# A change to a kernel

A Trainium2 kernel in Tile. Each change is traced through the code before it is run; then its result is given, and at the end why.

## The inputs

From the reference program:

~~~python
D_MODEL = 1024
BATCH = 1
SEQ = 2048
DEPTH = 1
CONV_WIDTH = 3
CONV_DIM = D_MODEL
CONV_GROUPS = 8
SGU_DIM = D_MODEL
SGU_HEADS = 8
SGU_HEAD_DIM = SGU_DIM // SGU_HEADS
CHUNK = 128
N_BRANCHES = 2
D_FF = 4 * D_MODEL
IN_COLS = 3 * CONV_DIM + 2 * SGU_DIM + N_BRANCHES * D_MODEL
EPS = 1e-6
kernel_name = "hybrid_shortconv_chunked_sgu_block"
SPLIT_POINTS = [
    CONV_DIM,
    2 * CONV_DIM,
    3 * CONV_DIM,
    3 * CONV_DIM + SGU_DIM,
    3 * CONV_DIM + 2 * SGU_DIM,
    3 * CONV_DIM + 2 * SGU_DIM + D_MODEL,
]
_first_inputs = setup_inputs
_narrow_inputs = setup_inputs
~~~

The reference program's inputs, by name, type and shape:

~~~text
x: float32 [1, 2048, 1024]
norm_mix: float32 [1, 1024]
w_in: float32 [1, 1024, 7168]
conv_w: float32 [1, 3, 1024]
sgu_w: float32 [1, 8, 128, 128]
sgu_b: float32 [1, 8, 128]
sgu_ln_g: float32 [1, 1024]
sgu_ln_b: float32 [1, 1024]
w_out: float32 [1, 1024, 1024]
norm_mlp: float32 [1, 1024]
w_ff1: float32 [1, 1024, 4096]
w_ff2: float32 [1, 4096, 1024]
final_norm: float32 [1024]
~~~

## The kernel

This version passes the check below.

~~~python
from contextlib import ExitStack
import concourse.bass as bass
import concourse.tile as tile
from concourse import mybir
from concourse.masks import make_identity
from concourse._compat import with_exitstack
F32 = mybir.dt.float32
F32R = mybir.dt.float32r
BF16 = mybir.dt.bfloat16
AF = mybir.ActivationFunctionType
ALU = mybir.AluOpType
P = 128
D = 1024
KT = D // P
EPS = 1e-6
HB = 512
BLK = 2 * HB
CH = HB // P
WARM = 20
NF = 32
NPAIR = NF // 2
ORDER = "1674253"
GROUP = {"1": "b", "6": "b", "7": "b", "4": "b", "2": "d", "5": "c", "3": "c"}
QUARTER = {"2": (0, 0), "3": (0, 1), "4": (1, 0), "5": (1, 1)}
C_SEG, B_SEG, A_SEG, U_SEG, V_SEG, GA_SEG, GB_SEG = range(7)
G_MIX, G_MLP, G_CONV, G_LN = 0, 1, 2, 5
@with_exitstack
def hybrid_block_kernel(
    ctx: ExitStack,
    tc: tile.TileContext,
    x: bass.AP,
    norm_mix: bass.AP,
    w_in: bass.AP,
    conv_w: bass.AP,
    sgu_w: bass.AP,
    sgu_b: bass.AP,
    sgu_ln_g: bass.AP,
    sgu_ln_b: bass.AP,
    w_out: bass.AP,
    norm_mlp: bass.AP,
    w_ff1: bass.AP,
    w_ff2: bass.AP,
    final_norm: bass.AP,
    out: bass.AP,
):
    nc = tc.nc
    x, out = x[0], out[0]
    w_in, w_out, w_ff1, w_ff2 = w_in[0], w_out[0], w_ff1[0], w_ff2[0]
    S = x.shape[0]
    NBLK = S // BLK
    H = sgu_w.shape[1]
    lo, hi = slice(0, HB), slice(HB, D)
    def pool(name, bufs, **kw):
        return ctx.enter_context(tc.tile_pool(name=name, bufs=bufs, reuse_waits="tile", **kw))
    const = pool("const", 1)
    stat = pool("stat", 12)
    psum = ctx.enter_context(tc.tile_pool(name="psum", bufs=8, space=bass.MemoryType.PSUM))
    hold = pool("hold", 1)
    wunit = pool("wunit", 4)
    rawq = pool("rawq", 9)
    half = pool("half", 8)
    big = pool("big", 12)
    count = [0]
    def nm(s):
        count[0] += 1
        return f"{s}_{count[0]}"
    def slot(dt=F32):
        return big.tile([P, D], dt, tag="big", name=nm("big"))
    def hf(dt=F32):
        return half.tile([P, HB], dt, tag="hf", name=nm("hf"))
    def rq():
        return rawq.tile([P, HB], F32, tag="rq", name=nm("rq"))
    def wtile():
        return wunit.tile([P, 2, HB], F32R, tag="wu", name=nm("wu"))
    def bank():
        return psum.tile([P, HB], F32, tag="ps", name=nm("ps"))
    def small(n):
        return stat.tile([P, n], F32, tag=f"st{n}", name=nm("st"))
    def held(place, dt=F32R):
        shape = [P, 2, CH, HB] if dt == F32R else [P, CH, D]
        return hold.tile(shape, dt, tag=f"hold{place}", name=nm("hold"))
    def add(o, a, b):
        nc.vector.tensor_tensor(o, a, b, ALU.add)
    def sub(o, a, b):
        nc.vector.tensor_tensor(o, a, b, ALU.subtract)
    def mul(o, a, b):
        nc.vector.tensor_tensor(o, a, b, ALU.mult)
    def copy(o, a):
        nc.scalar.activation(o, a, AF.Copy)
    def split(h, l, src):
        copy(h, src)
        sub(l, src, h.bitcast(F32))
    def split_new(src):
        u = wtile()
        split(u[:, 0, :], u[:, 1, :], src)
        return u
    def passes(ps, stat_of, mov_of, first, last, goes_on=False):
        for n, (a, b) in enumerate(((0, 0), (0, 1), (1, 0))):
            nc.tensor.matmul(
                ps,
                lhsT=stat_of(a),
                rhs=mov_of(b),
                start=first and n == 0,
                stop=last and n == 2,
                skip_group_check=goes_on,
            )
    ident = const.tile([P, P], F32, name="ident")
    make_identity(nc, ident)
    mhalf = const.tile([P, 1], F32, name="mhalf")
    nc.gpsimd.memset(mhalf, -0.5)
    junk = const.tile([P, D], BF16, name="junk")
    vecs = const.tile([P, 6 * KT], F32, name="vecs")
    zt = const.tile([P, 2, 2 + BLK], F32, name="zt")
    tails = const.tile([P, KT, 2], F32, name="tails")
    def dram(name, shape):
        return tc.dram_tile(shape, F32, name=name)
    blocks = range(NBLK)
    x1d = [[dram(f"x1d{b}_{i}", [P, D]) for i in range(2 * CH)] for b in blocks]
    h1d = [{p: dram(f"h1d{b}_{p}", [P, CH, HB]) for p in ORDER + "x"} for b in blocks]
    h2d = [{p: dram(f"h2d{b}_{p}", [P, CH, HB]) for p in ORDER} for b in blocks]
    mixd = [[dram(f"mixd{b}_{h}", [P, BLK]) for h in range(H)] for b in blocks]
    md = [{p: dram(f"md{b}_{p}", [P, CH, HB]) for p in ORDER} for b in blocks]
    hidd = [{p: dram(f"hidd{b}_{p}", [P, NPAIR, HB]) for p in ORDER} for b in blocks]
    sgd = [dram(f"sgd{i}", [P, D]) for i in range(3)]
    def vec(row, k):
        return vecs[:, row * KT + k : row * KT + k + 1]
    def load_vecs():
        rows = const.tile([6 * KT, P], F32, name="vec_rows")
        for n, v in ((G_MIX, norm_mix[0]), (G_MLP, norm_mlp[0]), (G_LN, sgu_ln_g[0])):
            nc.sync.dma_start(
                out=rows[n * KT : (n + 1) * KT, :], in_=v.rearrange("(k p) -> k p", p=P)
            )
        nc.sync.dma_start(
            out=rows[G_CONV * KT : (G_CONV + 3) * KT, :],
            in_=conv_w[0].rearrange("w (k p) -> (w k) p", p=P),
        )
        ps = bank()
        nc.tensor.transpose(ps[:, : 6 * KT], rows, ident[: 6 * KT, : 6 * KT])
        nc.vector.tensor_copy(vecs, ps[:, : 6 * KT])
    def rstd_of(ssq):
        v = small(1)
        nc.vector.tensor_scalar(v, ssq, 1.0 / D, EPS, ALU.mult, ALU.add)
        r = small(1)
        nc.gpsimd.tensor_tensor(r, v, mhalf, ALU.pow)
        return r
    def rms_row(t):
        ssq = small(1)
        nc.scalar.activation(junk, t, AF.Square, accum_out=ssq)
        nc.vector.tensor_scalar(t, t, rstd_of(ssq), None, ALU.mult)
    def quarter_jobs(row_of, g_row, dst, first_too=False):
        st = {}
        def begin(i):
            t = slot()
            nc.sync.dma_start(out=t, in_=row_of(i))
            rms_row(t)
            st[i] = t
        def turned(i):
            t, a = st.pop(i), slot()
            for k0 in (0, CH):
                ps = bank()
                for k in range(CH):
                    nc.tensor.transpose(
                        ps[:, k * P : (k + 1) * P], t[:, (k0 + k) * P : (k0 + k + 1) * P], ident
                    )
                g = vecs[:, g_row * KT + k0 : g_row * KT + k0 + CH]
                nc.vector.tensor_tensor(
                    a[:, k0 * P : (k0 + CH) * P].rearrange("p (k t) -> p k t", k=CH),
                    ps.rearrange("p (k t) -> p k t", k=CH),
                    g.unsqueeze(2).to_broadcast([P, CH, P]),
                    ALU.mult,
                )
            st["a", i] = a
        def sums(r):
            a1, a2 = st.pop(("a", r)), st.pop(("a", r + CH))
            a11, a12, a21, a22 = a1[:, lo], a1[:, hi], a2[:, lo], a2[:, hi]
            def sink(p, a):
                nc.gpsimd.dma_start(out=dst[p][:, r, :], in_=a)
            sink("1", a11)
            s1, s2, s3, s4 = hf(), hf(), hf(), hf()
            add(s1, a21, a22)
            sub(s2, s1, a11)
            sink("6", s2)
            sub(s3, a11, a21)
            sink("7", s3)
            sink("4", a22)
            sink("2", a12)
            sink("5", s1)
            sub(s4, a12, s2)
            sink("3", s4)
            if first_too:
                sink("x", a21)
        out = []
        for r in range(CH):
            for i in (r, r + CH):
                out += [lambda i=i: begin(i), lambda i=i: turned(i)]
            out.append(lambda r=r: sums(r))
        return out
    def quarters(hq, src, p, place=None):
        parts = []
        def load():
            for r in range(CH):
                t = rq()
                nc.sync.dma_start(out=t, in_=src[p][:, r, :])
                parts.append(t)
        def prep():
            t = held(place or p)
            for r, part in enumerate(parts):
                tr = slice(r * P, (r + 1) * P)
                split(t[:, 0, :, tr], t[:, 1, :, tr], part.rearrange("p (k t) -> p k t", k=CH))
            hq[p] = t
        return load, prep
    def step(load, prep, run):
        return {"load": load, "prep": prep, "run": run, "before": []}
    def nothing():
        pass
    def bring(s, load, prep):
        f, g = s["load"], s["prep"]
        s["load"] = lambda: (load(), f())
        s["prep"] = lambda: (prep(), g())
    def drive(steps, loads_ahead, prep_ahead):
        nl, npre = 0, 0
        for s, st in enumerate(steps):
            while nl < min(len(steps), s + loads_ahead + 1):
                steps[nl]["load"]()
                nl += 1
            while npre < min(len(steps), s + prep_ahead + 1):
                steps[npre]["prep"]()
                npre += 1
            for f in st["before"]:
                f()
            st["run"]()
    def weight_sums(p, raw, st, keep):
        b11, b12, b21, b22 = raw
        if p == "6":
            sub(b11, b12, b11)
            sub(b12, b22, b12)
        if p == "6" or (p == "4" and not keep):
            t = hf()
            sub(t, b22, b11)
            st["t2"] = t
        if p == "4":
            sub(st["t2"], b21, st["t2"])
        return {
            "1": b11, "6": st.get("t2"), "7": b12, "4": st.get("t2"),
            "2": b21, "5": b11, "3": b22,
        }[p]
    def pair_steps(hq, cols, sink):
        raw, units, st = [], {}, {}
        def load():
            for n in range(2):
                for k in range(2):
                    t = rq()
                    src = cols[n][k * HB : (k + 1) * HB, :]
                    nc.sync.dma_start(
                        out=t.rearrange("p (k c) -> p k c", k=CH),
                        in_=src.rearrange("(k p) c -> p k c", p=P),
                    )
                    raw.append(t)
        def prep(p):
            b11, b21, b12, b22 = raw
            units[p] = split_new(weight_sums(p, (b11, b12, b21, b22), st, True))
        def run(p):
            first = p in "125"
            if first:
                st[GROUP[p]] = bank()
            ps = st[GROUP[p]]
            u, h = units.pop(p), hq[p]
            for k in range(CH):
                passes(
                    ps,
                    lambda a: u[:, a, k * P : (k + 1) * P],
                    lambda b: h[:, b, k, :],
                    first and k == 0,
                    k == CH - 1,
                    not first,
                )
            if p in "167":
                st["s" + p] = hf()
                copy(st["s" + p], ps)
            else:
                m, n = QUARTER[p]
                sink(m, n, ps, {"2": st["s1"], "3": st["s6"], "5": st["s7"], "4": None}[p])
        return {
            p: step(load if p == "1" else nothing, lambda p=p: prep(p), lambda p=p: run(p))
            for p in ORDER
        }
    def stagger(pairs):
        place = {}
        for i, pr in enumerate(pairs):
            for n, p in enumerate(ORDER):
                place[7 * i + 2 * n + 1] = pr[p]
        return [place[k] for k in sorted(place)]
    def plus(t, ps, addend):
        if addend is None:
            return ps
        add(t, ps, addend)
        return t
    sg = {}
    def load_sgu():
        wt = slot()
        w3 = wt.rearrange("p (h s) -> p h s", h=H)
        nc.sync.dma_start(out=w3, in_=sgu_w[0].rearrange("h t s -> t h s"))
        mask = rq()[:, :P]
        nc.gpsimd.memset(mask, 1.0)
        nc.gpsimd.affine_select(
            out=mask,
            in_=mask,
            pattern=[[-1, P]],
            compare_op=ALU.is_ge,
            fill=0.0,
            base=0,
            channel_multiplier=1,
        )
        for h in range(H):
            mul(w3[:, h, :], w3[:, h, :], mask)
        sg["w3"] = w3
    def turn_sgu():
        w3 = sg.pop("w3")
        sg["w"] = []
        for q in range(H // 4):
            t = slot(F32R)
            t4 = t.rearrange("p (h a t) -> p h a t", h=4, a=2)
            ps = bank()
            for i in range(4):
                nc.tensor.transpose(ps[:, i * P : (i + 1) * P], w3[:, 4 * q + i, :], ident)
            ps3 = ps.rearrange("p (h t) -> p h t", h=4)
            copy(t4[:, :, 0, :], ps3)
            sub(t4[:, :, 1, :], ps3, t4[:, :, 0, :].bitcast(F32))
            nc.gpsimd.dma_start(out=sgd[q], in_=t.bitcast(F32))
            sg["w"].append(t)
    def sgu_product(h, parts):
        ps = bank()
        for c in range(2):
            o = ps[:, c * 2 * P : (c + 1) * 2 * P]
            r = sg["w"][(h + c) // 4][:, (h + c) % 4 * 2 * P : ((h + c) % 4 + 1) * 2 * P]
            for n, part in enumerate(parts):
                nc.tensor.matmul(o, lhsT=part(h + c), rhs=r, start=n == 0, stop=n == 1)
        return ps.rearrange("p (c a t) -> p c a t", c=2, a=2)
    def sgu_bias():
        lnb, t = slot(), slot()
        nc.sync.dma_start(out=lnb, in_=sgu_ln_b[0].partition_broadcast(P))
        nc.sync.dma_start(out=t, in_=sgu_b[0].rearrange("h t -> (h t)").partition_broadcast(P))
        bh, bl = slot(F32R), slot(F32R)
        split(bh, bl, lnb)
        parts = [lambda g, v=v: v[:, g * P : (g + 1) * P] for v in (bh, bl)]
        for h in range(0, H, 2):
            p4 = sgu_product(h, parts)
            th = t[:, h * P : (h + 2) * P].rearrange("p (c t) -> p c t", c=2)
            add(th, p4[:, :, 0, :], th)
            add(th, p4[:, :, 1, :], th)
        nc.gpsimd.dma_start(out=sgd[2], in_=t)
        sg["bias"] = t
    def reload_sgu():
        sg["w"] = []
        for q in range(2):
            t = slot(F32R)
            nc.sync.dma_start(out=t.bitcast(F32), in_=sgd[q])
            sg["w"].append(t)
        sg["bias"] = slot()
        nc.sync.dma_start(out=sg["bias"], in_=sgd[2])
    def ln_jobs(blk, m, gv, sums):
        st = {}
        def norm(i):
            t = gv[i]
            mu, nmu, ssq = small(1), small(1), small(1)
            add(mu, sums[:, 2 * i : 2 * i + 1], sums[:, 2 * i + 1 : 2 * i + 2])
            nc.vector.tensor_scalar(nmu, mu, -1.0 / D, None, ALU.mult)
            nc.vector.tensor_scalar(t, t, nmu, None, ALU.add)
            nc.scalar.activation(junk, t, AF.Square, accum_out=ssq)
            nc.vector.tensor_scalar(t, t, rstd_of(ssq), None, ALU.mult)
            vh, vl = slot(F32R), slot(F32R)
            split(vh, vl, t)
            gv[i] = None
            st[i] = (vh, vl)
        def mix(i, q):
            vh, vl = st[i]
            t = hf()
            t3 = t.rearrange("p (h t) -> p h t", h=4)
            for c in (0, 2):
                h = 4 * q + c
                parts = [lambda g, v=v: v[:, g * P : (g + 1) * P] for v in (vh, vl)]
                p4 = sgu_product(h, parts)
                for e in range(2):
                    g, o = vec(G_LN, h + e), t3[:, c + e, :]
                    b = sg["bias"][:, (h + e) * P : (h + e + 1) * P]
                    nc.vector.scalar_tensor_tensor(o, p4[:, e, 1, :], g, b, ALU.mult, ALU.add)
                    nc.vector.scalar_tensor_tensor(o, p4[:, e, 0, :], g, o, ALU.mult, ALU.add)
                    c0 = m * HB + i * P
                    nc.gpsimd.dma_start(out=mixd[blk][h + e][:, c0 : c0 + P], in_=o)
            if q == 1:
                st.pop(i)
        jobs = []
        for i in range(CH):
            jobs += [lambda i=i: norm(i), nothing, lambda i=i: mix(i, 0), lambda i=i: mix(i, 1)]
        return jobs
    def v_steps(blk, hq, done):
        steps = []
        for m in range(2):
            st = {}
            for h in range(2):
                for k in range(KT):
                    def load(k=k, h=h, r=[]):
                        t = rq()
                        c0 = V_SEG * D + h * HB
                        nc.sync.dma_start(out=t, in_=w_in[k * P : (k + 1) * P, c0 : c0 + HB])
                        return t
                    box = {}
                    def prep(box=box):
                        box["u"] = split_new(box.pop("raw"))
                    def run(m=m, h=h, k=k, box=box, st=st):
                        if h == 0 and k == 0:
                            st["gv"], st["sums"] = [None] * CH, small(2 * CH)
                        if k == 0:
                            st["banks"] = [bank() for _ in range(CH)]
                        u = box.pop("u")
                        a_of = hq[("12", "x4")[m][k // CH]]
                        for i in range(CH):
                            passes(
                                st["banks"][i],
                                lambda a: a_of[:, a, k % CH, i * P : (i + 1) * P],
                                lambda b: u[:, b, :],
                                k == 0,
                                k == KT - 1,
                            )
                        if k < KT - 1:
                            return
                        for i in range(CH):
                            if h == 0:
                                st["gv"][i] = slot()
                            nc.scalar.activation(
                                st["gv"][i][:, h * HB : (h + 1) * HB],
                                st["banks"][i],
                                AF.Gelu_apprx_tanh,
                                accum_out=st["sums"][:, 2 * i + h : 2 * i + h + 1],
                            )
                        if h == 1:
                            done(m, st["gv"], st["sums"])
                    steps.append(
                        step(lambda f=load, box=box: box.update(raw=f()), prep, run)
                    )
        return steps
    def in_steps(blk, hq):
        pairs = []
        for j in range(CH):
            st = {}
            def tok(m):
                return slice(m * HB, (m + 1) * HB)
            def ztok(m):
                return slice(2 + m * HB, 2 + (m + 1) * HB)
            def start(j=j, st=st):
                st["cs"] = [slot() for _ in range(2)]
                for n in range(2):
                    if blk == 0:
                        nc.gpsimd.memset(zt[:, n, 0:2], 0.0)
                    else:
                        nc.gpsimd.tensor_copy(zt[:, n, 0:2], tails[:, j + CH * n, :])
            def c_sink(m, n, ps, a, st=st):
                o = st["cs"][n][:, tok(m)]
                if a is None:
                    copy(o, ps)
                else:
                    add(o, ps, a)
            def a_sink(m, n, ps, a, j=j, st=st):
                z, c = zt[:, n, ztok(m)], st["cs"][n][:, tok(m)]
                mul(z, plus(z, ps, a), c)
                if (m, n) == QUARTER[ORDER[-1]]:
                    st.pop("cs")
                    st["y"] = [slot() for _ in range(2)]
                    for e in range(2):
                        y, k = st["y"][e], j + CH * e
                        nc.scalar.activation(
                            y, zt[:, e, 0:BLK], AF.Copy, scale=vec(G_CONV, k)
                        )
                        for w in (1, 2):
                            nc.vector.scalar_tensor_tensor(
                                y, zt[:, e, w : w + BLK], vec(G_CONV + w, k), y, ALU.mult, ALU.add
                            )
                        if blk + 1 < NBLK:
                            nc.gpsimd.tensor_copy(tails[:, k, :], zt[:, e, BLK : BLK + 2])
            def b_sink(m, n, ps, a, st=st):
                y = st["y"][n][:, tok(m)]
                mul(y, y, plus(hf() if a is not None else None, ps, a))
            def gate(act, name, last, m, n, ps, a, j=j, st=st):
                t = hf()
                nc.scalar.activation(t, plus(t, ps, a), act)
                o = st[name][n][:, tok(m)]
                mul(o, o, t)
                if last and (m, n) == QUARTER[ORDER[-1]]:
                    finish(j, st)
            def load_mix(j=j, st=st):
                st["mix"] = [slot() for _ in range(2)]
                for n in range(2):
                    nc.gpsimd.dma_start(out=st["mix"][n], in_=mixd[blk][j + CH * n])
            def finish(j, st):
                y1, y2 = st.pop("y")
                m1, m2 = st.pop("mix")
                add(y1, y1, m1)
                add(y2, y2, m2)
                a11, a21, a12, a22 = y1[:, lo], y1[:, hi], y2[:, lo], y2[:, hi]
                s1, s2, s3, s4 = m1[:, lo], m1[:, hi], m2[:, lo], m2[:, hi]
                add(s1, a21, a22)
                sub(s3, a11, a21)
                sub(s2, s1, a11)
                sub(s4, a12, s2)
                for p, src in zip(ORDER, (a11, s2, s3, a22, a12, s1, s4)):
                    nc.gpsimd.dma_start(out=md[blk][p][:, j, :], in_=src)
            def u_gate(*a, last, j=j, st=st, gate=gate):
                gate(AF.Gelu_apprx_tanh, "mix", last, *a)
            def ga_gate(*a, last, gate=gate):
                gate(AF.Sigmoid, "y", last, *a)
            def gb_gate(*a, last, gate=gate):
                gate(AF.Sigmoid, "mix", last, *a)
            def with_last(f, last):
                return lambda m, n, ps, a: f(m, n, ps, a, last=last)
            if j % 2 == 0:
                order = [
                    (C_SEG, c_sink), (A_SEG, a_sink), (U_SEG, with_last(u_gate, False)),
                    (B_SEG, b_sink), (GA_SEG, with_last(ga_gate, False)),
                    (GB_SEG, with_last(gb_gate, True)),
                ]
            else:
                order = [
                    (C_SEG, c_sink), (A_SEG, a_sink), (GB_SEG, with_last(gb_gate, False)),
                    (B_SEG, b_sink), (GA_SEG, with_last(ga_gate, False)),
                    (U_SEG, with_last(u_gate, True)),
                ]
            for n, (seg, sink) in enumerate(order):
                cols = [
                    w_in[:, seg * D + (j + CH * e) * P : seg * D + (j + CH * e + 1) * P]
                    for e in range(2)
                ]
                pr = pair_steps(hq, cols, sink)
                if n == 0:
                    pr["4"]["before"].append(start)
                if n == 2:
                    pr["7"]["before"].append(load_mix)
                pairs.append(pr)
        return stagger(pairs)
    def row_steps(a_src, w, rows_of, nk, i0, x1, places, finish):
        wrows, hid, banks, units, hraw = ({}, {}), {}, {}, {}, {}
        np_ = (nk + CH - 1) // CH
        def load(p, n):
            if p in "16":
                e = "16".index(p)
                if n % CH == 0:
                    wrows[e][n // CH] = held(places[e][n // CH], F32)
                r0 = rows_of(i0 + n)[e]
                nc.sync.dma_start(out=wrows[e][n // CH][:, n % CH, :], in_=w[r0 : r0 + P, :])
            t = rq()
            nc.sync.dma_start(out=t, in_=a_src[p][:, i0 + n, :])
            hraw[p, n] = t
        def prep(p, n):
            if n % CH == 0:
                hid[p, n // CH] = held(places[2]())
            h = hid[p, n // CH]
            split(h[:, 0, n % CH, :], h[:, 1, n % CH, :], hraw.pop((p, n)))
            w1 = wrows[0][n // CH][:, n % CH, :]
            raw = (w1[:, lo], w1[:, hi], None, None)
            if p != "1":
                w2 = wrows[1][n // CH][:, n % CH, :]
                raw = raw[:2] + (w2[:, lo], w2[:, hi])
            units[p, n] = split_new(weight_sums(p, raw, {}, False))
        def run(p, n):
            first = p in "125"
            if first and n == 0:
                banks[GROUP[p]] = [bank() for _ in range(CH)]
            u = units.pop((p, n))
            h = hid[p, n // CH]
            for r in range(CH):
                passes(
                    banks[GROUP[p]][r],
                    lambda a: h[:, a, n % CH, r * P : (r + 1) * P],
                    lambda b: u[:, b, :],
                    first and n == 0,
                    n == nk - 1,
                    not first,
                )
            if n < nk - 1:
                return
            for r in range(CH):
                m, c = {"1": (0, 0), "6": (0, 1), "7": (1, 1)}.get(p) or QUARTER[p]
                t = x1[r + m * CH][:, c * HB : (c + 1) * HB]
                add(t, banks[GROUP[p]][r], t)
                if p not in "167":
                    finish(r + m * CH, c)
        return [
            step(
                lambda p=p, n=n: load(p, n),
                lambda p=p, n=n: prep(p, n),
                lambda p=p, n=n: run(p, n),
            )
            for p in ORDER
            for n in range(nk)
        ]
    def rows_in(x1, src):
        for i in range(2 * CH):
            x1[i] = slot()
            nc.sync.dma_start(out=x1[i], in_=src(i))
    def rotate(names):
        k = [0]
        def nxt():
            k[0] += 1
            return names[(k[0] - 1) % len(names)]
        return nxt
    def out_steps(blk, nxt):
        x1, halves = [None] * (2 * CH), set()
        def finish(i, h):
            if (i, 1 - h) in halves:
                nc.gpsimd.dma_start(out=x1d[blk][i], in_=x1[i])
                x1[i] = None
            halves.add((i, h))
        steps = row_steps(
            md[blk], w_out, lambda i: (i * P, (i + CH) * P), CH, 0, x1, ("1", "6", nxt), finish
        )
        r0 = blk * BLK
        steps[1]["before"].append(
            lambda: rows_in(x1, lambda i: x[r0 + i * P : r0 + (i + 1) * P, :])
        )
        return steps
    def ff1_steps(blk, hq):
        def one(i):
            st = {}
            def sink(m, n, ps, a):
                if not st:
                    st["m"] = [slot(), slot()]
                t = st["m"][n][:, m * HB : (m + 1) * HB]
                nc.scalar.activation(t, plus(t, ps, a), AF.Relu)
                nc.scalar.activation(t, t, AF.Square)
                if (m, n) != QUARTER[ORDER[-1]]:
                    return
                m1, m2 = st["m"]
                a11, a21, a12, a22 = m1[:, lo], m1[:, hi], m2[:, lo], m2[:, hi]
                s12, s34 = slot(), slot()
                s1, s2, s3, s4 = s12[:, lo], s12[:, hi], s34[:, lo], s34[:, hi]
                add(s1, a21, a22)
                sub(s3, a11, a21)
                sub(s2, s1, a11)
                sub(s4, a12, s2)
                for p, src in zip(ORDER, (a11, s2, s3, a22, a12, s1, s4)):
                    nc.gpsimd.dma_start(out=hidd[blk][p][:, i, :], in_=src)
            return sink
        return stagger(
            [
                pair_steps(
                    hq, [w_ff1[:, (2 * i + n) * P : (2 * i + n + 1) * P] for n in range(2)], one(i)
                )
                for i in range(NPAIR)
            ]
        )
    def ff2_steps(blk, nxt):
        x1, fs = [None] * (2 * CH), {}
        sums = {}
        def finish(i, h):
            if not sums:
                sums["t"] = small(2 * CH)
                sums["fin"] = slot()
                nc.sync.dma_start(out=sums["fin"], in_=final_norm.partition_broadcast(P))
            fin = sums["fin"]
            t = x1[i]
            th = t[:, h * HB : (h + 1) * HB]
            ssq = small(1)
            nc.scalar.activation(junk[:, :HB], th, AF.Square, accum_out=ssq)
            mul_fin = lambda: mul(th, th, fin[:, h * HB : (h + 1) * HB])
            if i not in fs:
                fs[i] = sums["t"][:, i : i + 1]
                nc.vector.tensor_scalar(fs[i], ssq, 1.0 / D, EPS, ALU.mult, ALU.add)
                mul_fin()
                return
            v, r = small(1), small(1)
            nc.vector.scalar_tensor_tensor(v, ssq, 1.0 / D, fs[i], ALU.mult, ALU.add)
            nc.gpsimd.tensor_tensor(r, v, mhalf, ALU.pow)
            mul_fin()
            r0 = blk * BLK + i * P
            nc.scalar.activation(t[:, lo], t[:, lo], AF.Copy, scale=r)
            nc.scalar.dma_start(out=out[r0 : r0 + P, lo], in_=t[:, lo])
            nc.vector.tensor_scalar(t[:, hi], t[:, hi], r, None, ALU.mult)
            nc.scalar.dma_start(out=out[r0 : r0 + P, hi], in_=t[:, hi])
        steps = []
        for chunk in range(2):
            nk = NPAIR // 2
            steps += row_steps(
                hidd[blk],
                w_ff2,
                lambda i: (2 * i * P, (2 * i + 1) * P),
                nk,
                chunk * nk,
                x1,
                ("16", "72", nxt),
                finish if chunk == 1 else lambda i, h: None,
            )
        steps[2]["before"].append(lambda: rows_in(x1, lambda i: x1d[blk][i]))
        return steps
    wz = wtile()
    nc.vector.memset(wz.bitcast(F32), 0.0)
    ps = bank()
    for _ in range(WARM):
        nc.tensor.matmul(ps, lhsT=wz[:, 0, :P], rhs=wz[:, 0, :], start=True, stop=True)
    hqs = [{} for _ in blocks]
    h0, first = hqs[0], {}
    def first_rows(m):
        t = held("67"[m], F32)
        for i in range(CH):
            r0 = m * HB + i * P
            nc.sync.dma_start(out=t[:, i, :], in_=x[r0 : r0 + P, :])
        first["rows", m] = t
    def first_norm(m):
        for i in range(CH):
            rms_row(first["rows", m][:, i, :])
    def first_turn(m, k):
        t = first["rows", m]
        p = ("12", "x4")[m][k // CH]
        if k % CH == 0:
            h0[p] = held("3" if p == "x" else p)
        ps = bank()
        for i in range(CH):
            nc.tensor.transpose(ps[:, i * P : (i + 1) * P], t[:, i, k * P : (k + 1) * P], ident)
        g = vec(G_MIX, k)
        hh, hl = h0[p][:, 0, k % CH, :], h0[p][:, 1, k % CH, :]
        nc.scalar.activation(hh, ps, AF.Copy, scale=g)
        nc.vector.scalar_tensor_tensor(hl, ps, g, hh.bitcast(F32), ALU.mult, ALU.subtract)
        if m == 0:
            a = hf()
        else:
            if k % 2 == 0:
                first["pair"] = slot()
            a = first["pair"][:, (k % 2) * HB : (k % 2 + 1) * HB]
        nc.scalar.activation(a, ps, AF.Copy, scale=g)
        first[p, k % CH] = a
    def first_sums(k):
        a11, a12, a21, a22 = [first.pop((p, k)) for p in "12x4"]
        add(a22, a21, a22)
        sub(a21, a11, a21)
        sub(a11, a22, a11)
        sub(a12, a12, a11)
        first["4", k] = a12
        for p, a in (("6", a11), ("7", a21), ("5", a22)):
            if k == 0:
                h0[p] = held(p)
            split(h0[p][:, 0, k, :], h0[p][:, 1, k, :], a)
    def first_last():
        h0["3"] = held("3")
        for k in range(CH):
            split(h0["3"][:, 0, k, :], h0["3"][:, 1, k, :], first.pop(("4", k)))
    first_rows(0)
    load_vecs()
    late = {}
    def done(blk):
        def f(m, gv, sums):
            late[blk, m] = ln_jobs(blk, m, gv, sums)
        return f
    def at(steps, n, f):
        steps[n]["before"].append(f)
    def spread(steps, n0, every, count, jobs_of):
        for i in range(count):
            at(steps, int(n0 + i * every), lambda i=i: jobs_of()[i]())
    phases = []
    for blk in blocks:
        hq = hqs[blk]
        v, inn = v_steps(blk, hq, done(blk)), in_steps(blk, hq)
        if blk == 0:
            for k in range(2, KT):
                at(v, k - 1, lambda k=k: first_turn(0, k))
            at(v, 1, lambda: first_rows(1))
            at(v, 2, lambda: load_sgu())
            at(v, 6, lambda: first_norm(1))
            at(v, 7, turn_sgu)
            at(v, 9, sgu_bias)
            for k in range(KT):
                at(v, 10 + k // 2, lambda k=k: first_turn(1, k))
            for k in range(CH):
                at(v, 15 + 3 * k, lambda k=k: first_sums(k))
            bring(inn[0], nothing, nothing)
            at(inn, 0, first_last)
        else:
            at(v, 0, reload_sgu)
            for n, (p, place) in enumerate((("1", None), ("2", None), ("x", "3"), ("4", None))):
                bring(v[n * 4 + (n > 1) * 8], *quarters(hq, h1d[blk], p, place))
            for n, p in enumerate("675"):
                bring(v[22 + 3 * n], *quarters(hq, h1d[blk], p))
            bring(inn[4], *quarters(hq, h1d[blk], "3"))
        spread(v, 17, 0.9, 16, lambda blk=blk: late[blk, 0])
        spread(inn, 0, 0.8, 16, lambda blk=blk: late[blk, 1])
        if blk + 1 < NBLK:
            r0 = (blk + 1) * BLK
            jobs = quarter_jobs(
                lambda i, r0=r0: x[r0 + i * P : r0 + (i + 1) * P, :], G_MIX, h1d[blk + 1], True
            )
            spread(inn, 44, 5, len(jobs), lambda jobs=jobs: jobs)
        phases += v + inn
    def h2_jobs(blk):
        return quarter_jobs(lambda i: x1d[blk][i], G_MLP, h2d[blk])
    hqs = [{} for _ in blocks]
    outs = [out_steps(blk, rotate("74253")) for blk in blocks]
    ff1s = [ff1_steps(blk, hqs[blk]) for blk in blocks]
    for blk in blocks:
        for n, p in enumerate(ORDER):
            bring(ff1s[blk][(0, 1, 2, 3, 4, 6, 8)[n]], *quarters(hqs[blk], h2d[blk], p))
    jobs = h2_jobs(0)
    spread(outs[1], 1, 0.8, len(jobs), lambda jobs=jobs: jobs)
    jobs2 = h2_jobs(1)
    spread(ff1s[0], 16, 4, len(jobs2), lambda: jobs2)
    for ph in outs + ff1s + [ff2_steps(blk, rotate("453")) for blk in blocks]:
        phases += ph
    first_norm(0)
    for k in range(2):
        first_turn(0, k)
    drive(phases, 8, 3)
_INS = [
    "x", "norm_mix", "w_in", "conv_w", "sgu_w", "sgu_b", "sgu_ln_g", "sgu_ln_b",
    "w_out", "norm_mlp", "w_ff1", "w_ff2", "final_norm",
]
def kernel(**inputs):
    import numpy as _np
    import concourse.bacc as _bacc
    import concourse.tile as _tile
    from concourse.bass_utils import run_bass_kernel_spmd as _run
    nc = _bacc.Bacc(
        "TRN2", target_bir_lowering=False, num_devices=1, dynamic_dma_scratch_size=1024
    )
    arrays, args = {}, []
    for name in _INS:
        a = _np.ascontiguousarray(inputs[name])
        arrays[f"in_{name}_dram"] = a
        args.append(
            nc.dram_tensor(
                f"in_{name}_dram", a.shape, mybir.dt.from_np(a.dtype), kind="ExternalInput"
            ).ap()
        )
    shape = tuple(inputs["x"].shape)
    args.append(nc.dram_tensor("out_dram", shape, F32, kind="ExternalOutput").ap())
    with _tile.TileContext(nc) as tc:
        with tc.manual_schedule(engines={mybir.EngineType.PE, mybir.EngineType.SP}):
            hybrid_block_kernel(tc, *args)
    r = _run(nc, [arrays], core_ids=[0])
    return r.results[0]["out_dram"]
~~~

## The check

Each version is built for the chip and then run in the instruction-level simulator with its race detector on. The run must end, and the outputs must be finite and agree with the reference within bounds. A version can fail by a data race, a semaphore race, a deadlock, NaN or inf, wrong values, a read of memory that it has not written, or a refusal by the build. The simulator fills memory that was never written with NaN and refuses most reads of bytes that still belong to an earlier tile. Tile gives a tile its slot at its first write; tiles of one tag take their slots in the order in which the code first writes them, while other ready work may be reordered; a deadlock over slots is found when the kernel is built.

## Change 1, to the kernel above

~~~diff
--- before.py
+++ after.py
@@ -21,7 +21,9 @@
 NPAIR = NF // 2
 ORDER = "1674253"
 GROUP = {"1": "b", "6": "b", "7": "b", "4": "b", "2": "d", "5": "c", "3": "c"}
+ROW_ORDER = "1265734"
 QUARTER = {"2": (0, 0), "3": (0, 1), "4": (1, 0), "5": (1, 1)}
+ROW_QUARTER = {"1": (0, 0), "2": (0, 0), "6": (0, 1), "3": (0, 1), "5": (1, 1), "7": (1, 1), "4": (1, 0)}
 C_SEG, B_SEG, A_SEG, U_SEG, V_SEG, GA_SEG, GB_SEG = range(7)
 G_MIX, G_MLP, G_CONV, G_LN = 0, 1, 2, 5
 @with_exitstack
@@ -189,24 +191,23 @@
             sink("3", s4)
             if first_too:
                 sink("x", a21)
-        out = []
-        for r in range(CH):
-            for i in (r, r + CH):
-                out += [lambda i=i: begin(i), lambda i=i: turned(i)]
-            out.append(lambda r=r: sums(r))
-        return out
+        return begin, turned, sums
     def quarters(hq, src, p, place=None):
         parts = []
         def load():
-            for r in range(CH):
-                t = rq()
-                nc.sync.dma_start(out=t, in_=src[p][:, r, :])
+            for q in range(2):
+                t = slot()
+                r = src[p][:, 2 * q : 2 * q + 2, :]
+                nc.sync.dma_start(out=t.rearrange("p (r c) -> p r c", r=2), in_=r)
                 parts.append(t)
         def prep():
             t = held(place or p)
-            for r, part in enumerate(parts):
-                tr = slice(r * P, (r + 1) * P)
-                split(t[:, 0, :, tr], t[:, 1, :, tr], part.rearrange("p (k t) -> p k t", k=CH))
+            for q, part in enumerate(parts):
+                a, b = [
+                    t[:, e, :, 2 * q * P : 2 * (q + 1) * P].rearrange("p k (r t) -> p r k t", r=2)
+                    for e in range(2)
+                ]
+                split(a, b, part.rearrange("p (r k t) -> p r k t", r=2, k=CH))
             hq[p] = t
         return load, prep
     def step(load, prep, run):
@@ -389,10 +390,7 @@
                     nc.gpsimd.dma_start(out=mixd[blk][h + e][:, c0 : c0 + P], in_=o)
             if q == 1:
                 st.pop(i)
-        jobs = []
-        for i in range(CH):
-            jobs += [lambda i=i: norm(i), nothing, lambda i=i: mix(i, 0), lambda i=i: mix(i, 1)]
-        return jobs
+        return norm, mix
     def v_steps(blk, hq, done):
         steps = []
         for m in range(2):
@@ -540,8 +538,8 @@
         wrows, hid, banks, units, hraw = ({}, {}), {}, {}, {}, {}
         np_ = (nk + CH - 1) // CH
         def load(p, n):
-            if p in "16":
-                e = "16".index(p)
+            if p in "12":
+                e = "12".index(p)
                 if n % CH == 0:
                     wrows[e][n // CH] = held(places[e][n // CH], F32)
                 r0 = rows_of(i0 + n)[e]
@@ -578,10 +576,10 @@
             if n < nk - 1:
                 return
             for r in range(CH):
-                m, c = {"1": (0, 0), "6": (0, 1), "7": (1, 1)}.get(p) or QUARTER[p]
+                m, c = ROW_QUARTER[p]
                 t = x1[r + m * CH][:, c * HB : (c + 1) * HB]
                 add(t, banks[GROUP[p]][r], t)
-                if p not in "167":
+                if p in "2734":
                     finish(r + m * CH, c)
         return [
             step(
@@ -589,20 +587,21 @@
                 lambda p=p, n=n: prep(p, n),
                 lambda p=p, n=n: run(p, n),
             )
-            for p in ORDER
+            for p in ROW_ORDER
             for n in range(nk)
         ]
-    def rows_in(x1, src):
-        for i in range(2 * CH):
-            x1[i] = slot()
-            nc.sync.dma_start(out=x1[i], in_=src(i))
+    def rows_in(x1, src, m, place=None):
+        t = None if place is None else held(place, F32)
+        for i in range(CH):
+            x1[m * CH + i] = slot() if t is None else t[:, i, :]
+            nc.sync.dma_start(out=x1[m * CH + i], in_=src(m * CH + i))
     def rotate(names):
         k = [0]
         def nxt():
             k[0] += 1
             return names[(k[0] - 1) % len(names)]
         return nxt
-    def out_steps(blk, nxt):
+    def out_steps(blk, w_at, nxt, rows_at):
         x1, halves = [None] * (2 * CH), set()
         def finish(i, h):
             if (i, 1 - h) in halves:
@@ -610,12 +609,15 @@
                 x1[i] = None
             halves.add((i, h))
         steps = row_steps(
-            md[blk], w_out, lambda i: (i * P, (i + CH) * P), CH, 0, x1, ("1", "6", nxt), finish
+            md[blk], w_out, lambda i: (i * P, (i + CH) * P), CH, 0, x1, (w_at[0], w_at[1], nxt), finish
         )
         r0 = blk * BLK
-        steps[1]["before"].append(
-            lambda: rows_in(x1, lambda i: x[r0 + i * P : r0 + (i + 1) * P, :])
-        )
+        for m in range(2):
+            steps[(1, 6)[m]]["before"].append(
+                lambda m=m: rows_in(
+                    x1, lambda i: x[r0 + i * P : r0 + (i + 1) * P, :], m, rows_at[m]
+                )
+            )
         return steps
     def ff1_steps(blk, hq):
         def one(i):
@@ -685,10 +687,13 @@
                 nk,
                 chunk * nk,
                 x1,
-                ("16", "72", nxt),
+                ("14", "25", nxt),
                 finish if chunk == 1 else lambda i, h: None,
             )
-        steps[2]["before"].append(lambda: rows_in(x1, lambda i: x1d[blk][i]))
+        for m in range(2):
+            steps[(4, 12)[m]]["before"].append(
+                lambda m=m: rows_in(x1, lambda i: x1d[blk][i], m)
+            )
         return steps
     wz = wtile()
     nc.vector.memset(wz.bitcast(F32), 0.0)
@@ -750,10 +755,28 @@
         return f
     def at(steps, n, f):
         steps[n]["before"].append(f)
-    def spread(steps, n0, every, count, jobs_of):
-        for i in range(count):
-            at(steps, int(n0 + i * every), lambda i=i: jobs_of()[i]())
+    def at_jobs(steps, n0, every, lag, jobs):
+        begin, turned, sums = jobs
+        for n in range(2 * CH):
+            i = n // 2 + CH * (n % 2)
+            s = n0 + int(n * every)
+            at(steps, s, lambda i=i: begin(i))
+            at(steps, s + lag, lambda i=i: turned(i))
+            if n % 2:
+                at(steps, s + lag + 1, lambda r=n // 2: sums(r))
+    def at_mixes(steps, n0, every, lag, jobs_of):
+        for i in range(CH):
+            at(steps, n0 + i * every, lambda i=i: jobs_of()[0](i))
+            for q in range(2):
+                at(steps, n0 + i * every + lag + q, lambda i=i, q=q: jobs_of()[1](i, q))
     phases = []
+    def weave(steps):
+        if phases:
+            tail, head = phases[-4:], steps[:4]
+            phases[-4:] = [f for ab in zip(tail, head) for f in ab]
+            phases.extend(steps[4:])
+        else:
+            phases.extend(steps)
     for blk in blocks:
         hq = hqs[blk]
         v, inn = v_steps(blk, hq, done(blk)), in_steps(blk, hq)
@@ -769,38 +792,49 @@
                 at(v, 10 + k // 2, lambda k=k: first_turn(1, k))
             for k in range(CH):
                 at(v, 15 + 3 * k, lambda k=k: first_sums(k))
-            bring(inn[0], nothing, nothing)
-            at(inn, 0, first_last)
+            at(inn, 4, first_last)
         else:
             at(v, 0, reload_sgu)
             for n, (p, place) in enumerate((("1", None), ("2", None), ("x", "3"), ("4", None))):
                 bring(v[n * 4 + (n > 1) * 8], *quarters(hq, h1d[blk], p, place))
             for n, p in enumerate("675"):
-                bring(v[22 + 3 * n], *quarters(hq, h1d[blk], p))
-            bring(inn[4], *quarters(hq, h1d[blk], "3"))
-        spread(v, 17, 0.9, 16, lambda blk=blk: late[blk, 0])
-        spread(inn, 0, 0.8, 16, lambda blk=blk: late[blk, 1])
+                bring(v[19 + 3 * n], *quarters(hq, h1d[blk], p))
+            bring(inn[5], *quarters(hq, h1d[blk], "3"))
+        at_mixes(v, 17, 3, 4, lambda blk=blk: late[blk, 0])
+        at_mixes(inn, 4, 2, 4, lambda blk=blk: late[blk, 1])
         if blk + 1 < NBLK:
             r0 = (blk + 1) * BLK
             jobs = quarter_jobs(
                 lambda i, r0=r0: x[r0 + i * P : r0 + (i + 1) * P, :], G_MIX, h1d[blk + 1], True
             )
-            spread(inn, 44, 5, len(jobs), lambda jobs=jobs: jobs)
-        phases += v + inn
+            at_jobs(inn, 44, 11, 8, jobs)
+        weave(v)
+        weave(inn)
     def h2_jobs(blk):
         return quarter_jobs(lambda i: x1d[blk][i], G_MLP, h2d[blk])
     hqs = [{} for _ in blocks]
-    outs = [out_steps(blk, rotate("74253")) for blk in blocks]
+    nxt_g = rotate("673")
+    outs = [
+        out_steps(0, "16", rotate("7425"), (None, None)),
+        out_steps(1, "74", rotate("3162162"), ("5", "3")),
+    ]
     ff1s = [ff1_steps(blk, hqs[blk]) for blk in blocks]
     for blk in blocks:
         for n, p in enumerate(ORDER):
-            bring(ff1s[blk][(0, 1, 2, 3, 4, 6, 8)[n]], *quarters(hqs[blk], h2d[blk], p))
-    jobs = h2_jobs(0)
-    spread(outs[1], 1, 0.8, len(jobs), lambda jobs=jobs: jobs)
-    jobs2 = h2_jobs(1)
-    spread(ff1s[0], 16, 4, len(jobs2), lambda: jobs2)
-    for ph in outs + ff1s + [ff2_steps(blk, rotate("453")) for blk in blocks]:
-        phases += ph
+            load, prep = quarters(hqs[blk], h2d[blk], p)
+            s = ff1s[blk][(0, 1, 2, 3, 4, 6, 8)[n]]
+            if blk == 0:
+                at(outs[1], min(27, 20 + n), load)
+                bring(s, nothing, prep)
+            elif n < 2:
+                at(ff1s[0], 7 * NPAIR - 10 + n, load)
+                bring(s, nothing, prep)
+            else:
+                bring(s, load, prep)
+    at_jobs(outs[1], 1, 1.5, 5, h2_jobs(0))
+    at_jobs(ff1s[0], 16, 10, 6, h2_jobs(1))
+    for ph in outs + ff1s + [ff2_steps(blk, nxt_g) for blk in blocks]:
+        weave(ph)
     first_norm(0)
     for k in range(2):
         first_turn(0, k)
~~~

### Trace

1. The hunks, in diff order.
- `ROW_ORDER` and `ROW_QUARTER` are new constants for the row phases.
- `quarter_jobs` now returns `begin, turned, sums`.
- `quarters` loads two [P,1024] tiles of tag `big` instead of four `rq` tiles, and its split views become 4-D.
- `ln_jobs` returns `norm, mix`.
- `row_steps` loads weights at passes "1" and "2", runs in `ROW_ORDER`, and calls `finish` at "2734". PSUM groups b, d and c are affected.
- `rows_in` loads one half, optionally into a held place.
- `out_steps` and `ff2_steps` get new places and two row loads each.
- `at_jobs` and `at_mixes` replace `spread`.
- `weave` interleaves four tail steps with four head steps.
- The schedule at the end moves the h2 loads and jobs.

2. Is the algebra right in the new order? `weight_sums` overwrites b11 and b12 only at "6". "1" precedes that and needs the raw b11. "2" reads b21, which nothing overwrites. "5" and "7" follow "6" and read the altered b11 and b12. "4" builds `t2` from b22, altered b11 and b21. The second weight half is first needed at "2", where `if p in "12"` now loads it; `prep` for "1" passes None. Quadrants: (0,0) gets M1 and M2, (0,1) gets M1+M6 and then M5+M3, (1,1) gets M5 and M1+M6+M7, (1,0) gets the full b sum. These equal the earlier additions, and `ROW_QUARTER` agrees with the old dictionary. Values close.

3. When is `finish` called? It runs for "2" on (0,0), "7" on (1,1), "3" on (0,1), "4" on (1,0). Each row sees two calls, after its last add in each half: "5" adds to (1,1) before "7", "6" to (0,1) before "3", "1" to (0,0) before "2". In `out_steps` the store to `x1d` happens on the second call: rows 0-3 at "3", rows 4-7 at "4", n=3.

4. The `quarters` views: `src[p][:, 2q:2q+2, :]` is [P,2,512], and the tile view is [P,2,512]. The split destination becomes [P,r,k,t] with shape 2,4,128, as does the source. Column q*256+r*128+t of each k matches the old `tr`. This closes.

5. PSUM in the row phases. `psum` has `bufs=8`, each tile [P,512] fp32, one 2 KiB bank; the Trainium skill's PSUM page gives 8 banks per partition, so no ninth exists. With nk=4 the steps are "1": 0-3, "2": 4-7, "6": 8-11, "5": 12-15, "7": 16-19, "3": 20-23, "4": 24-27.
- Group b takes four banks at step 0, and since "6", "7" and "4" are not in "125", `banks["b"]` stays in use until the adds of step 27.
- Group d takes four at step 4, released by the adds after step 7.
- Group c takes four at step 12, until step 23.

So steps 4-7 and 12-23 hold all eight banks. In the old order b ended at "4" before d began, leaving four free.

6. Does anything else want a bank in those windows? `at_jobs(outs[1], 1, 1.5, 5, h2_jobs(0))`: n=0 gives s=1, so `begin(0)` is at step 1 and `turned(0)` at step 6. n=1 gives s=2, `turned(4)` at 7. n=2: s=4, turned at 9. n=4: s=7, turned at 12. n=6: s=10, at 15. n=7: s=11, at 16. `turned` does `ps = bank()` and `nc.tensor.transpose(ps[...], ...)`.

7. At step 6, `drive` executes `for f in st["before"]: f()` ahead of `st["run"]()`. The transposes of `turned(0)` thus stand on PE before the "2", n=2 matmuls. At that point b's four banks and d's four are already first-written, by steps 0 and 4. Could a bank free up? d is read only in `run` once `n < nk - 1` fails, at step 7; that needs the step 6 and step 7 matmuls. b is read after step 3 and again after 11, and is written until 27. Neither can be released before step 6's matmuls.

8. Might PE run the step 6 matmuls first? The build wraps the kernel in `tc.manual_schedule(engines={mybir.EngineType.PE, mybir.EngineType.SP})`, which names PE; its body is not printed, but the name says PE keeps the code's order. Then the transpose waits for a bank, and the bank waits for matmuls behind that transpose: a cycle. Even a scheduler that got past step 6 would meet the step 15 transposes with b and c full.

9. Does `weave` relieve this? It mixes only outs[1] steps 0-3 with the tail of outs[0], giving t0 h0 t1 h1 t2 h2 t3 h3. There b of block 0 and b of block 1 hold eight banks, and the old b frees after t3. Steps 4-7 follow untouched. No relief.

10. The same weave raises a second question: is `x1d[0]` written before `begin` reads it? `begin(4)` sits before outs[1] step 2, which is h2. Rows 4-7 of `x1d[0]` are stored by `finish` in t3, which comes after h2 in the code. The load `nc.sync.dma_start(out=t, in_=row_of(i))` therefore reads `x1d[0][4]` ahead of its only write, so unwritten DRAM would feed `rms_row`. That is a separate fault.

11. Remaining places, briefly. `late[blk,0]` is set at v step 15 and first used at 17; `late[blk,1]` is set at v step 31, woven before inn step 4. `first_last` at inn 4 follows the last reader of place "3". `h2d[0]` loads start at outs[1] step 20, after the last `sums` at 17. `md[1]` is complete long before outs[1]. The pair steps use single banks, leaving room for their jobs.

12. Weighing: the ninth bank at outs[1] step 6 is a cycle over slots that the build should find before anything is simulated. The early read of `x1d[0][4]` is certain in code order too, but would show as unwritten data only if a build existed. The forecast is a deadlock at build, with the unwritten read as the alternative.

Verdict before the run: it deadlocks (chance of passing: 4 in 100).

### Result

The version deadlocked.

~~~text
DeadlockException: Deadlock detected!
Tile ps_1751_10767 (needed by I-10768, InstMatmult from kernel.py::164) is waiting for a slot of tag 'ps' of pool 'psum' (bufs=8); all of that tag's slots are held by ps_1701_10514, ps_1702_10515, ps_1703_10516, ps_1704_10517, ps_1734_10701, ps_1735_10702, ps_1736_10703, ps_1737_10704.
Tile wu_1755_10799 (needed by I-10800, InstActivation from kernel.py::91) is waiting for a slot of tag 'wu' of pool 'wunit' (bufs=4); all of that tag's slots are held by wu_1727_10666, wu_1729_10689, wu_1741_10726, wu_1748_10758.
If the tiles on a line above must be live at the same time, raise bufs= for their tag or give some of them another tag.
  line 865, in kernel: with _tile.TileContext(nc) as tc:
~~~

## Trying a fix

Steps 5 to 8 found it: `ps_1751_10767` is the bank of `turned(0)`; the listed holders are groups b, `ps_1701` to `ps_1704`, and d, `ps_1734` to `ps_1737`. The `wu` line follows from the stopped PE. Step 10's early `begin(4)` is mended with it.

~~~diff
--- before.py
+++ after.py
@@ -832,5 +832,5 @@
             else:
                 bring(s, load, prep)
-    at_jobs(outs[1], 1, 1.5, 5, h2_jobs(0))
+    at_jobs(outs[1], 3, 0.6, 5, h2_jobs(0))
     at_jobs(ff1s[0], 16, 10, 6, h2_jobs(1))
     for ph in outs + ff1s + [ff2_steps(blk, nxt_g) for blk in blocks]:
~~~

Transposes now stand at steps 8 to 12, after d is released and ahead of c's banks; begins run at 3 to 7, after the stores of rows 4 to 7. Sums end at 13, before the loads at 20. Eight row tiles plus two turned tiles fit `big`'s twelve slots. The main risk is a later slot conflict in ff1 or ff2 that the deadlock hid. Chance of passing: 76 in 100.

The patched version produced NaN or inf.

~~~text
NonfiniteError: mixd0_4_144 has 16384 nan elements, 12.5%
~~~

### A second try, on top of the first

The first fault is gone: a build exists and the run now shows one that the deadlock hid. `mixd0_4` is `mixd[0][4]`, [128,1024]; 16384 elements, 12.5%, are one 128-column piece. `load_mix` for j=0 stands before pair 2's pass "7". Its stagger place is 7*2+2*2+1=19, `inn` index 15, and it reads heads 0 and 4. `at_mixes(inn, 4, 2, 4, ...)` puts `mix(3, 1)`, which writes heads 4 to 7, at 4+6+4+1=15 too. `in_steps` appended `load_mix` first, so it reads the last piece of head 4 before it is written. Head 0 comes from `mix(3, 0)` at 14. The last mix must come by step 14, in both blocks. The one lag serves both and leaves the norms after `late[blk, 1]` is set.

~~~diff
--- before.py
+++ after.py
@@ -802,5 +802,5 @@
             bring(inn[5], *quarters(hq, h1d[blk], "3"))
         at_mixes(v, 17, 3, 4, lambda blk=blk: late[blk, 0])
-        at_mixes(inn, 4, 2, 4, lambda blk=blk: late[blk, 1])
+        at_mixes(inn, 4, 2, 3, lambda blk=blk: late[blk, 1])
         if blk + 1 < NBLK:
             r0 = (blk + 1) * BLK
~~~

With lag 3 the mixes stand at steps 7 to 14, each after its norm, and `load_mix` at 15 follows every writer of heads 0 and 4. `vh` and `vl` live one step less. About five `hf` tiles of the pair steps are live there, leaving room within eight, and banks suffice. The remaining risk is a changed slot order, or another early read later in the program; neither shows in a recount. Chance of passing: 86 in 100.

The patched version passed the check.

The run confirms both moves together. It does not show the early read of `x1d[0][4]` by itself, and the patched version was not run on a chip. The patch cures both faults for the check, giving up the wide spacing of the h2 jobs (1.5 steps, now 0.6) and one step of mix lag. "The last mix must come by step 14" is too strong: moving `load_mix` past step 15 would also order it.

## Why change 1 failed

The first rule comes from the message and `bufs=8`: a ninth live tile waits for a slot, and with PE held in code order it cannot wait for one whose release needs matmuls behind it. Before the change the row groups ran b, then d, then c, so four banks stayed free for the interleaved transposes.

The second fault has another rule. Tile orders a read after the writes that stand before it in the code. A load that stands ahead of a write does not wait for it; if nothing has written those bytes before, the simulator shows them as NaN.

In the kernel before the change, `spread(inn, 0, 0.8, 16, ...)` put its last job at int(15 * 0.8) = 12, three steps before the `load_mix` that reads those heads. `at_mixes` with lag 4 moved that job to the same step as the load, and the load's function was appended to `before` first.

On a chip. The build stops while the instructions are being ordered, so no program exists and nothing reaches a chip.

The trace in hindsight. The forecast of a deadlock was right, and steps 5 to 7 decided it. Step 8 rested on a guess, that `manual_schedule` keeps PE in code order; the reported deadlock is consistent with it.

Step 10's early read stands in the code of change 1; in the patched version `begin(4)` is at step 3, after the last woven tail step. Step 11 checked when `late[blk,1]` is set, but not when its mixes end against `load_mix`, and so missed the fault that the first try's run showed.

To carry over. When accumulation groups are reordered in a kernel whose PE keeps the code's order, list which groups hold slots of the PSUM pool at each step and check that every interleaved job calling `bank()` runs where a slot is already free or can be freed without PE work that stands behind the job. When jobs are rescheduled, compare the last writer's step with the first reader's, and within one step the order of the `before` list.
